# A change to a kernel

A Trainium2 kernel in Tile. Each change is traced through the code before it is run; then its result is given, and at the end why.

## The inputs

From the reference program:

~~~python
D_MODEL = 2048
BATCH = 1
SEQ = 256
DEPTH = 2
N_A = DEPTH // 2
N_B = DEPTH - N_A
POOL_WINDOWS = (2, 4, 8, 16)
N_POOL_GROUPS = len(POOL_WINDOWS)
POOL_GROUP_DIM = D_MODEL // N_POOL_GROUPS
QK_NOPE_DIM = 128
QK_ROPE_DIM = 64
V_HEAD_DIM = 128
N_HEADS = D_MODEL // V_HEAD_DIM
KV_LORA_RANK = D_MODEL // 4
Q_LORA_RANK = ((1536 * D_MODEL // 7168 + 127) // 128) * 128
Q_HEAD_DIM = QK_NOPE_DIM + QK_ROPE_DIM
SM_SCALE = Q_HEAD_DIM ** -0.5
ROPE_THETA = 10000.0
Q_BLOCK = 128
FFN_DIM = ((8 * D_MODEL // 3 + 255) // 256) * 256
N_MOD = 6
EPS = 1e-6
kernel_name = "yoco_pool_mla_adaln_trunk"
_drawn_inputs = setup_inputs
def setup_inputs(seed: int = 0) -> dict:
    key = jax.random.key(seed)
    ks = jax.random.split(key, 32)
    f32 = jnp.float32
    def nrm(k, shape, std):
        return jax.random.normal(k, shape, f32) * std
    def gain(k, shape):
        return 1.0 + 0.02 * jax.random.normal(k, shape, f32)
    D, F, H = D_MODEL, FFN_DIM, N_HEADS
    positions = (jax.random.randint(ks[2], (BATCH, 1), 0, 1024, dtype=jnp.int32)
                 + jnp.arange(SEQ, dtype=jnp.int32)[None, :])
    return {
        "x": nrm(ks[0], (BATCH, SEQ, D), 1.0),
        "c": nrm(ks[1], (BATCH, D), 1.0),
        "positions": positions,
        "mod_w": nrm(ks[3], (DEPTH, D, N_MOD * D), 0.5 * D ** -0.5),
        "mod_b": nrm(ks[4], (DEPTH, N_MOD * D), 0.02),
        "norm_mix": gain(ks[5], (DEPTH, D)),
        "norm_ffn": gain(ks[6], (DEPTH, D)),
        "pool_w": nrm(ks[7], (N_A, N_POOL_GROUPS, POOL_GROUP_DIM, POOL_GROUP_DIM), POOL_GROUP_DIM ** -0.5),
        "pool_scale": gain(ks[8], (N_A, D)),
        "kv_mod_w": nrm(ks[9], (D, 2 * D), 0.5 * D ** -0.5),
        "kv_mod_b": nrm(ks[10], (2 * D,), 0.02),
        "kv_in_norm": gain(ks[11], (D,)),
        "w_dkv": nrm(ks[12], (D, KV_LORA_RANK), D ** -0.5),
        "kv_norm": gain(ks[13], (KV_LORA_RANK,)),
        "w_uk": nrm(ks[14], (KV_LORA_RANK, H * QK_NOPE_DIM), KV_LORA_RANK ** -0.5),
        "w_uv": nrm(ks[15], (KV_LORA_RANK, H * V_HEAD_DIM), KV_LORA_RANK ** -0.5),
        "w_kr": nrm(ks[16], (D, QK_ROPE_DIM), D ** -0.5),
        "w_dq": nrm(ks[17], (N_B, D, Q_LORA_RANK), D ** -0.5),
        "q_norm": gain(ks[18], (N_B, Q_LORA_RANK)),
        "w_uq": nrm(ks[19], (N_B, Q_LORA_RANK, H * Q_HEAD_DIM), Q_LORA_RANK ** -0.5),
        "w_o": nrm(ks[20], (N_B, H * V_HEAD_DIM, D), (H * V_HEAD_DIM) ** -0.5),
        "ffn_gate": nrm(ks[21], (DEPTH, D, F), D ** -0.5),
        "ffn_up": nrm(ks[22], (DEPTH, D, F), D ** -0.5),
        "ffn_down": nrm(ks[23], (DEPTH, F, D), F ** -0.5),
        "final_norm": gain(ks[24], (D,)),
    }
def setup_inputs(seed=0):
    import zlib
    import numpy as np
    out = dict(_drawn_inputs(seed))
    spreads = {}
    factors = {'norm_mix': 8.0,
     'norm_ffn': 6.677,
     'pool_scale': 8.0,
     'kv_mod_b': 8.0,
     'kv_in_norm': 26.648,
     'kv_norm': 33.003,
     'q_norm': 26.88,
     'final_norm': 8.107}
    for name, (base, spread) in spreads.items():
        noise = np.random.default_rng([zlib.crc32(name.encode()), seed]).standard_normal(out[name].shape)
        drawn = base * np.exp(spread * noise) if base else spread * noise
        out[name] = __import__('jax').numpy.asarray(drawn.astype(out[name].dtype))
    for name, factor in factors.items():
        out[name] = (out[name] * factor).astype(out[name].dtype)
    return out
~~~

## The kernel

This version passes the check below.

~~~python
from contextlib import ExitStack, nullcontext
import numpy as np
import concourse.bass as bass
import concourse.tile as tile
from concourse import mybir
from concourse._compat import with_exitstack
F32 = mybir.dt.float32
F32R = mybir.dt.float32r
I32 = mybir.dt.int32
AF = mybir.ActivationFunctionType
ALU = mybir.AluOpType
AX = mybir.AxisListType
P = 128
T = 256
NT = T // P
D = 2048
KD = D // P
CH = 512
ND = D // CH
F = 5632
NF = F // CH
H = 16
NOPE = 128
ROPE = 64
HALF = ROPE // 2
QH = NOPE + ROPE
LORA = 512
KL = LORA // P
SCALE = QH ** -0.5
EPS = 1e-6
WINDOWS = (2, 4, 8, 16)
NEG = -1e30
MAGIC = 12582912.0
C_ID = 0
C_MASK = C_ID + P
C_SWAP = C_MASK + P
C_FREQ = C_SWAP + P
C_SIGN = C_FREQ + 1
C_END = C_SIGN + 1
BAND_W = T + P
FFN_STEPS = "p0 p1 t0 p2 t1 p3 t2 p4 p5 d0 t3 t4 p6 t5 d1 p7 t6 p8 t7 p9 t8 d2 p10 t9 t10 d3".split()
BEGUN = 5
GM_PE = (3, 8, KD - 2, KD - 1)
R_FFN0, R_MLA, R_FFN1 = 0.8, 0.6, 1.0
R_G0, R_G1 = 0, 0
LATE, MLA_LATE = 2, 16
V_C, V_NM, V_NF, V_KVIN, V_KVN, V_QN, V_END = 0, 16, 48, 80, 96, 100, 104
def shape_constants():
    con = np.zeros((P, C_END), np.float32)
    con[:, C_ID:C_ID + P] = np.eye(P, dtype=np.float32)
    q = np.arange(P)
    con[:, C_MASK:C_MASK + P] = np.where(q[None, :] <= q[:, None], 0.0, NEG)
    con[q, C_SWAP + (q ^ HALF)] = 1.0
    freq = (10000.0 ** (-np.arange(0, ROPE, 2, dtype=np.float64) / ROPE)).astype(np.float32)
    con[:, C_FREQ] = freq[q % HALF]
    con[:, C_SIGN] = np.where(q % ROPE < HALF, -1.0, 1.0)
    band = np.zeros((P, len(WINDOWS), BAND_W), np.float32)
    t = np.arange(T)
    for g, w in enumerate(WINDOWS):
        lag = t[None, :] - t[:, None]
        cnt = np.minimum(t + 1, w).astype(np.float32)
        full = np.where((lag >= 0) & (lag < w), np.float32(1.0) / cnt[None, :], np.float32(0.0))
        full = (full - np.eye(T, dtype=np.float32)).astype(np.float32)
        band[:, g, :T] = full[:P]
        band[:, g, T:] = full[P:, P:]
    return con, band.reshape(P, -1)
@with_exitstack
def tile_trunk(ctx: ExitStack, tc: tile.TileContext, a: dict, out: bass.AP):
    nc = tc.nc
    sync, act, dve, pe, pool = nc.sync, nc.scalar, nc.vector, nc.tensor, nc.gpsimd
    const = ctx.enter_context(tc.tile_pool(name="const", bufs=1))
    work = ctx.enter_context(tc.tile_pool(name="work", bufs=1))
    psum = ctx.enter_context(tc.tile_pool(name="psum", bufs=8, space=bass.MemoryType.PSUM))
    n_names = [0]
    def nm(s):
        n_names[0] += 1
        return f"{s}_{n_names[0]}"
    def raw_t(shape, dt=F32):
        return work.tile(shape, dt, tag="raw", bufs=6, name=nm("raw"))
    def hl_t(shape, dt=F32R):
        return work.tile(shape, dt, tag="hl", bufs=6, name=nm("hl"))
    def act_t(shape, dt=F32R):
        return work.tile(shape, dt, tag="act", bufs=8, name=nm("act"))
    def t2k(shape, dt=F32):
        return work.tile(shape, dt, tag="t2k", bufs=7, name=nm("t2k"))
    def small(shape, dt=F32, bufs=4):
        return work.tile(shape, dt, tag="sm", bufs=bufs, name=nm("sm"))
    def ps_t():
        return psum.tile([P, CH], F32, tag="ps", name=nm("ps"))
    con = const.tile([P, C_END], F32, name="con")
    sync.dma_start(con, a["con"])
    ident = con[:, C_ID:C_ID + P]
    mask = con[:, C_MASK:C_MASK + P]
    swap = con[:, C_SWAP:C_SWAP + P]
    ones = const.tile([P, P], F32, name="ones")
    pool.memset(ones, 1.0)
    mhalf = const.tile([P, NT], F32, name="mhalf")
    pool.memset(mhalf, -0.5)
    vrows = t2k([V_END, P])
    sync.dma_start(vrows[V_C:V_C + 16], a["c"].rearrange("b (r q) -> (b r) q", q=P))
    sync.dma_start(vrows[V_NM:V_NM + 32], a["norm_mix"].rearrange("l (r q) -> (l r) q", q=P))
    sync.dma_start(vrows[V_NF:V_NF + 32], a["norm_ffn"].rearrange("l (r q) -> (l r) q", q=P))
    sync.dma_start(vrows[V_KVIN:V_KVIN + 16], a["kv_in_norm"].rearrange("(r q) -> r q", q=P))
    sync.dma_start(vrows[V_KVN:V_KVN + 4], a["kv_norm"].rearrange("(r q) -> r q", q=P))
    sync.dma_start(vrows[V_QN:V_QN + 4], a["q_norm"].rearrange("l (r q) -> (l r) q", q=P))
    vps = ps_t()
    pe.transpose(vps[:, :V_END], vrows, ident[:V_END, :V_END])
    vcol = const.tile([P, V_END], F32, name="vcol")
    dve.tensor_copy(vcol, vps[:, :V_END])
    s_col = const.tile([P, KD], F32, name="s_col")
    act.activation(s_col, vcol[:, V_C:V_C + KD], AF.Silu)
    x = const.tile([P, NT, D], F32, name="x")
    cols = const.tile([P, 10, KD], F32, name="cols")
    class Part:
        def __init__(self, w, b, done):
            self.w, self.b, self.done, self.kt = w, b, done, 0
        def unit(self):
            if self.kt == 0:
                self.acc = work.tile([P, D], F32, tag="acc", bufs=2, name=nm("acc"))
                pool.memset(self.acc, 0.0)
                sync.dma_start(self.acc[0:1, :], self.b)
            r = raw_t([P, D])
            sync.dma_start(r, self.w[self.kt * P:(self.kt + 1) * P, :])
            self.add(r)
            self.kt += 1
            if self.kt == KD:
                self.done(self.acc)
        def add(self, r):
            dve.scalar_tensor_tensor(out=self.acc, in0=r, scalar=s_col[:, self.kt:self.kt + 1],
                                     in1=self.acc, op0=ALU.mult, op1=ALU.add)
    class SharedPart(Part):
        def add(self, r):
            if self.kt == 0:
                self.banks = [ps_t() for _ in range(ND)]
            if self.kt not in GM_PE:
                super().add(r)
                return
            if self.kt == KD - 2:
                for j in range(ND):
                    pe.matmul(self.banks[j], lhsT=ones, rhs=self.acc[:, j * CH:(j + 1) * CH], start=False, stop=False)
            rep = t2k([P, P])
            act.activation(rep, ones, AF.Copy, scale=s_col[:, self.kt:self.kt + 1])
            for j in range(ND):
                pe.matmul(self.banks[j], lhsT=rep, rhs=r[:, j * CH:(j + 1) * CH], start=self.kt == GM_PE[0],
                          stop=self.kt == KD - 1)
    class BlockPart:
        def __init__(self, w, b, col, done, shared):
            self.w, self.b, self.col, self.done, self.shared, self.kt = w, b, col, done, shared, 0
            self.banks = None
        def unit(self):
            pick = slice(self.col, self.col + CH)
            if self.kt == 0:
                self.acc = work.tile([P, 2, CH], F32, tag="acc", bufs=2, name=nm("acc"))
                pool.memset(self.acc, 0.0)
                sync.dma_start(self.acc[0:1], self.b.rearrange("o (i n) -> o i n", i=2)[:, :, pick])
                if self.shared:
                    self.banks = [ps_t() for _ in range(2)]
            r = raw_t([P, 2, 2, CH])
            rows = self.w[self.kt * P:(self.kt + 2) * P, :].rearrange("(k p) (i n) -> p k i n", p=P, i=2)
            for k in range(2):
                sync.dma_start(r[:, k], rows[:, k, :, pick])
            for k in range(2):
                s_ = s_col[:, self.kt + k:self.kt + k + 1]
                if self.shared and k == 1:
                    for i in range(2):
                        pe.matmul(self.banks[i][0:1, :], lhsT=s_, rhs=r[:, k, i, :], start=self.kt == 0,
                                  stop=self.kt == KD - 2)
                else:
                    dve.scalar_tensor_tensor(out=self.acc, in0=r[:, k], scalar=s_, in1=self.acc,
                                             op0=ALU.mult, op1=ALU.add)
            self.kt += 2
            if self.kt == KD:
                self.done(self.acc, self.banks)
    def to_cols(fin):
        def done(acc):
            pt = ps_t()
            for j in range(KD):
                pe.matmul(pt[:, j:j + 1], lhsT=acc[:, j * P:(j + 1) * P], rhs=ones[:, 0:1], start=True, stop=True)
            fin(pt[:, :KD])
        return done
    def shift_to(i):
        return to_cols(lambda pt: dve.tensor_copy(cols[:, i, :], pt))
    def scale_to(i, g):
        return to_cols(lambda pt: dve.scalar_tensor_tensor(
            out=cols[:, i, :], in0=pt, scalar=1.0, in1=vcol[:, g:g + KD], op0=ALU.add, op1=ALU.mult))
    gates = {}
    def gate_to(name):
        def done(acc):
            g = work.tile([P, D], F32, tag="gate", bufs=1, name=nm("gate"))
            for j in range(ND):
                pt = ps_t()
                js = slice(j * CH, (j + 1) * CH)
                pe.matmul(pt, lhsT=ones, rhs=acc[:, js], start=True, stop=True)
                act.activation(g[:, js], pt, AF.Copy)
            gates[name] = g
        return done
    def mod_part(l, i, done):
        cs = slice(i * D, (i + 1) * D)
        return Part(a["mod_w"][l][:, cs], a["mod_b"][l:l + 1, cs], done)
    def kv_part(i, done):
        cs = slice(i * D, (i + 1) * D)
        return Part(a["kv_mod_w"][:, cs], a["kv_mod_b"][None, cs], done)
    C_SM0, C_AM0, C_SF0, C_AF0, C_SKV, C_AKV, C_SM1, C_AM1, C_SF1, C_AF1 = range(10)
    background = []
    def push(part, units=KD):
        background.extend([part] * units)
    def pump(n):
        for _ in range(min(n, len(background))):
            background.pop(0).unit()
    def pump_to(left):
        pump(len(background) - left)
    rate, credit = [0.0], [0.0]
    def tick():
        credit[0] += rate[0]
        while credit[0] >= 1.0:
            credit[0] -= 1.0
            pump(1)
    def split(r, shape):
        tick()
        hi, lo = hl_t(shape), hl_t(shape)
        with tc.high_priority(offset=100):
            act.activation(hi, r, AF.Copy)
        with tc.high_priority(offset=100):
            dve.tensor_tensor(out=lo, in0=r, in1=hi.bitcast(F32), op=ALU.subtract)
        return hi, lo
    early = {}
    def w_unit(src):
        if repr(src) in early:
            return early.pop(repr(src))
        shape = [P, KL, src.shape[1]]
        r = raw_t(shape)
        sync.dma_start(r, src.rearrange("(k p) n -> p k n", p=P))
        return split(r, shape)
    def w_early(src):
        early[repr(src)] = w_unit(src)
    def mm3(dst, sh, sl, wh, wl, first, last):
        pe.matmul(dst, lhsT=sh, rhs=wl, start=first, stop=False)
        pe.matmul(dst, lhsT=sh, rhs=wh, start=False, stop=False)
        pe.matmul(dst, lhsT=sl, rhs=wh, start=False, stop=last)
    def proj_unit(banks, t_, hi, lo, first, last):
        order = [(k, tok) for k in range(KL) for tok in range(NT)]
        if last:
            order.sort(key=lambda o: o[1])
        for k, tok in order:
            ts_ = slice(tok * P, (tok + 1) * P)
            mm3(banks[tok], t_[:, 0, k, ts_], t_[:, 1, k, ts_], hi[:, k, :], lo[:, k, :],
                first and k == 0, last and k == KL - 1)
    def proj(src, tiles):
        banks = [ps_t() for _ in range(NT)]
        for u in range(len(tiles)):
            hi, lo = w_unit(src[u * CH:(u + 1) * CH, :])
            proj_unit(banks, tiles[u], hi, lo, u == 0, u == len(tiles) - 1)
        return banks
    ssq = [None]
    def stat_start():
        ssq[0] = work.tile([P, NT, ND], F32, tag="ssq", bufs=2, name=nm("ssq"))
    def stat_piece(tok, j):
        junk = work.tile([P, CH], mybir.dt.bfloat16, tag="junk", bufs=1, name=nm("junk"))
        act.activation(junk, x[:, tok, j * CH:(j + 1) * CH], AF.Square, accum_out=ssq[0][:, tok, j:j + 1])
    def rsqrt_mean(dst, ss, n):
        v = small([P, NT])
        dve.tensor_scalar(out=v, in0=ss, scalar1=1.0 / n, scalar2=EPS, op0=ALU.mult, op1=ALU.add)
        pool.tensor_tensor(out=dst, in0=v, in1=mhalf, op=ALU.pow)
    def stat_finish():
        with tc.high_priority(offset=2000):
            ss = small([P, NT])
            dve.tensor_reduce(out=ss, in_=ssq[0], axis=AX.X, op=ALU.add)
            rstd = work.tile([P, NT], F32, tag="rstd", bufs=2, name=nm("rstd"))
            rsqrt_mean(rstd, ss, D)
        return rstd
    def scaled(rstd, j):
        pieces = []
        for tok in range(NT):
            xr = t2k([P, CH])
            dve.tensor_scalar(out=xr, in0=x[:, tok, j * CH:(j + 1) * CH], scalar1=rstd[:, tok:tok + 1], scalar2=None,
                              op0=ALU.mult)
            pieces.append(xr)
        return pieces
    def diagonals(rstd):
        dg = t2k([P, NT, P])
        for tok in range(NT):
          with urgent():
            dve.tensor_scalar(out=dg[:, tok, :], in0=ident, scalar1=rstd[:, tok:tok + 1], scalar2=None, op0=ALU.mult)
        return dg
    def modulated(dg, j, targets):
        with urgent() if j == 0 else nullcontext():
            return modulated_(dg, j, targets)
    def modulated_(dg, j, targets):
        tiles = [act_t([P, 2, KL, T]) for _ in targets]
        for h2 in range(2):
            pt = ps_t().rearrange("p (k t) -> p k t", k=2)
            for kk in range(2):
                for tok in range(NT):
                    d0 = j * CH + (2 * h2 + kk) * P
                    pe.matmul(pt[:, kk, tok * P:(tok + 1) * P], lhsT=x[:, tok, d0:d0 + P], rhs=dg[:, tok, :],
                              start=True, stop=True)
            for (ca, cb), t_ in zip(targets, tiles):
                for kk in range(2):
                    k = 2 * h2 + kk
                    scale, bias = (cols[:, i, j * KL + k:j * KL + k + 1] for i in (ca, cb))
                    full = t2k([P, T])
                    act.activation(full, pt[:, kk, :], AF.Identity, scale=scale, bias=bias)
                    act.activation(t_[:, 0, k, :], full, AF.Copy)
                    dve.tensor_tensor(out=t_[:, 1, k, :], in0=full, in1=t_[:, 0, k, :].bitcast(F32), op=ALU.subtract)
        return tiles
    def urgent():
        return tc.high_priority(offset=2000)
    def add_gated(bank, g, tok, j, stat):
        with urgent() if stat else nullcontext():
            add_gated_(bank, g, tok, j, stat)
    def add_gated_(bank, g, tok, j, stat):
        js = slice(j * CH, (j + 1) * CH)
        t_ = t2k([P, CH])
        dve.tensor_tensor(out=t_, in0=bank, in1=g[:, js], op=ALU.mult)
        dve.tensor_tensor(out=x[:, tok, js], in0=x[:, tok, js], in1=t_, op=ALU.add)
        if stat:
            stat_piece(tok, j)
    GATE, UP = range(2)
    def ffn_weights(l):
        return a["ffn_gate"][l], a["ffn_up"][l], a["ffn_down"][l]
    class Begun:
        def __init__(self, w, c, held):
            self.w, self.c, self.held, self.part = w[:, c * CH:(c + 1) * CH], c, held, None
        def block(self, j, t_):
            if not self.held or j == 0:
                self.banks = [ps_t() for _ in range(NT)]
            hi, lo = w_unit(self.w[j * CH:(j + 1) * CH, :])
            ends = not self.held
            proj_unit(self.banks, t_, hi, lo, ends or j == 0, ends or j == ND - 1)
            if not self.held:
                for tok in range(NT):
                    if j == 0:
                        act.activation(self.part[:, tok, :], self.banks[tok], AF.Copy)
                    else:
                        dve.tensor_tensor(out=self.part[:, tok, :], in0=self.banks[tok], in1=self.part[:, tok, :],
                                          op=ALU.add)
        def result(self):
            return [self.banks[tok] if self.held else self.part[:, tok, :] for tok in range(NT)]
    def begin(l, chunks, held):
        begun = {}
        for c in chunks:
            begun[c] = [Begun(w, c, c in held) for w in ffn_weights(l)[:2]]
            if c not in held:
                both = act_t([P, 2, NT, CH], F32)
                for i in range(2):
                    begun[c][i].part = both[:, i]
        return begun
    def ffn(l, hT, gate_name, begun, then, last_piece=None):
        wd = ffn_weights(l)[2]
        mids, nat, groups = {}, {}, [[0, 1, 2], [3, 4, 5], [6, 7, 8], [9, 10]]
        group_end = {g[-1]: g for g in groups}
        def project(c, which):
            if c in begun:
                begun[c][which].block(ND - 1, hT[ND - 1])
                return begun[c][which].result()
            return proj(ffn_weights(l)[which][:, c * CH:(c + 1) * CH], hT)
        def transposed(c):
            m = act_t([P, 2, KL, T])
            for tok in range(NT):
                pt = ps_t()
                for f in range(KL):
                    pe.transpose(pt[:, f * P:(f + 1) * P], nat[c][tok][:, f * P:(f + 1) * P], ident)
                v = pt.rearrange("p (f t) -> p f t", f=KL)
                ts_ = slice(tok * P, (tok + 1) * P)
                act.activation(m[:, 0, :, ts_], v, AF.Copy)
                dve.tensor_tensor(out=m[:, 1, :, ts_], in0=v, in1=m[:, 0, :, ts_].bitcast(F32), op=ALU.subtract)
            mids[c] = m
        def down(g):
            while gate_name not in gates:
                pump(1)
            last = g[-1] == NF - 1
            if last:
                stat_start()
            for j in range(ND):
                js = slice(j * CH, (j + 1) * CH)
                banks = [ps_t() for _ in range(NT)]
                for c in g:
                    hi, lo = w_unit(wd[c * CH:(c + 1) * CH, js])
                    proj_unit(banks, mids[c], hi, lo, c == g[0], c == g[-1])
                if last and j == ND - 1:
                    then()
                for tok in range(NT):
                    add_gated(banks[tok], gates[gate_name], tok, j, last)
                    if last and last_piece:
                        last_piece(tok, j)
        def project_chunk(c):
            gb = project(c, GATE)
            nat[c] = []
            for tok in range(NT):
                sg = t2k([P, CH])
                act.activation(sg, gb[tok], AF.Silu)
                nat[c].append(sg)
            ub = project(c, UP)
            for tok in range(NT):
                dve.tensor_tensor(out=nat[c][tok], in0=ub[tok], in1=nat[c][tok], op=ALU.mult)
        for step in FFN_STEPS:
            {"p": project_chunk, "t": transposed, "d": lambda i: down(groups[i])}[step[0]](int(step[1:]))
        return stat_finish()
    cos_t = const.tile([P, T], F32, name="cos_t")
    sin_t = const.tile([P, T], F32, name="sin_t")
    def rope_tables():
        pos_i = t2k([P, T], I32)
        sync.dma_start(pos_i, a["positions"][0:1, :].to_broadcast([P, T]))
        ang = t2k([P, T])
        dve.tensor_copy(ang, pos_i)
        dve.tensor_scalar(out=ang, in0=ang, scalar1=con[:, C_FREQ:C_FREQ + 1], scalar2=None, op0=ALU.mult)
        two_pi = 2.0 * np.pi
        parts, rest = [], two_pi
        for bits in (4, 11, 19):
            c_ = float(np.floor(rest * 2.0 ** bits) / 2.0 ** bits)
            parts.append(c_)
            rest -= c_
        parts.append(float(rest))
        kk = t2k([P, T])
        for unit in (65536.0, 1.0):
            dve.tensor_scalar(out=kk, in0=ang, scalar1=1.0 / (two_pi * unit), scalar2=MAGIC, op0=ALU.mult, op1=ALU.add)
            dve.tensor_scalar(out=kk, in0=kk, scalar1=MAGIC, scalar2=None, op0=ALU.subtract)
            for c_ in parts:
                dve.scalar_tensor_tensor(out=ang, in0=kk, scalar=-c_ * unit, in1=ang, op0=ALU.mult, op1=ALU.add)
        angc = t2k([P, T])
        dve.tensor_scalar(out=angc, in0=ang, scalar1=float(np.pi / 2), scalar2=None, op0=ALU.add)
        dve.tensor_scalar(out=kk, in0=angc, scalar1=float(np.pi), scalar2=-two_pi, op0=ALU.is_gt, op1=ALU.mult)
        dve.tensor_tensor(out=angc, in0=angc, in1=kk, op=ALU.add)
        for t_ in (ang, angc):
            dve.tensor_scalar(out=t_, in0=t_, scalar1=3.1415925, scalar2=-3.1415925, op0=ALU.min, op1=ALU.max)
        act.activation(cos_t, angc, AF.Sin)
        act.activation(sin_t, ang, AF.Sin)
        dve.tensor_scalar(out=sin_t, in0=sin_t, scalar1=con[:, C_SIGN:C_SIGN + 1], scalar2=None, op0=ALU.mult)
    def rope_start(bank):
        t_ = t2k([P, 2, T])
        act.activation(t_[:, 0, :], bank, AF.Copy)
        return t_
    def rope_end(t_, dsts):
        pt = ps_t()
        pe.matmul(pt[:, :T], lhsT=swap, rhs=t_[:, 0, :], start=True, stop=True)
        dve.tensor_tensor(out=t_[:, 1, :], in0=pt[:, :T], in1=sin_t, op=ALU.mult)
        dve.tensor_tensor(out=t_[:, 0, :], in0=t_[:, 0, :], in1=cos_t, op=ALU.mult)
        for rows, dst in dsts:
            dve.tensor_tensor(out=dst, in0=t_[rows, 0, :], in1=t_[rows, 1, :], op=ALU.add)
    for tok in range(NT):
        sync.dma_start(x[:, tok, :], a["x"][0, tok * P:(tok + 1) * P, :])
    band = hl_t([P, len(WINDOWS), BAND_W], F32)
    sync.dma_start(band, a["band"].rearrange("p (g n) -> p g n", g=len(WINDOWS)))
    psc = hl_t([P, D], F32)
    stat_start()
    for tok in range(NT):
        for j in range(ND):
            stat_piece(tok, j)
    rstd = stat_finish()
    push(mod_part(0, 0, shift_to(C_SM0)))
    push(mod_part(0, 1, scale_to(C_AM0, V_NM)))
    pump(KD)
    flat = hl_t([P, len(WINDOWS), T], F32)
    pooled = [act_t([P, 2, KL, T], F32) for _ in range(2)]
    for g in range(ND):
        pieces = scaled(rstd, g)
        pt = ps_t()
        pe.matmul(pt[:, :T], lhsT=ones, rhs=band[:, g, :T], start=True, stop=False)
        pe.matmul(pt[:, P:T], lhsT=ones, rhs=band[:, g, T:], start=False, stop=True)
        act.activation(flat[:, g, :], pt[:, :T], AF.Copy)
        for h2 in range(2):
            pt = ps_t().rearrange("p (k t) -> p k t", k=2)
            for i in range(2):
                ks = slice((2 * h2 + i) * P, (2 * h2 + i + 1) * P)
                pe.matmul(pt[:, i, :], lhsT=pieces[0][:, ks], rhs=band[:, g, :T], start=True, stop=False)
                pe.matmul(pt[:, i, P:T], lhsT=pieces[1][:, ks], rhs=band[:, g, T:], start=False, stop=True)
            act.activation(pooled[g // 2][:, g % 2, 2 * h2:2 * h2 + 2, :], pt, AF.Copy)
    rope_tables()
    pump(KD)
    wp = []
    for g in range(ND):
        wp.append(act_t([P, KL, CH], F32))
        sync.dma_start(wp[g], a["pool_w"][0, g].rearrange("(k p) n -> p k n", p=P))
    ps_row = t2k([P, CH])
    for j in range(ND):
        sync.dma_start(ps_row[j * 32:j * 32 + 1, :], a["pool_scale"][0:1, j * CH:(j + 1) * CH])
    for j in range(ND):
        pt = ps_t()
        pe.matmul(pt, lhsT=ones[j * 32:j * 32 + 1, :], rhs=ps_row[j * 32:j * 32 + 1, :], start=True, stop=True)
        act.activation(psc[:, j * CH:(j + 1) * CH], pt, AF.Copy)
    cs = slice(2 * D, 3 * D)
    gm = SharedPart(a["mod_w"][0][:, cs], a["mod_b"][0:1, cs], None)
    def gm_done(acc):
        g = work.tile([P, D], F32, tag="gate", bufs=1, name=nm("gate"))
        for j in range(ND):
            js = slice(j * CH, (j + 1) * CH)
            dve.tensor_tensor(out=g[:, js], in0=gm.banks[j], in1=psc[:, js], op=ALU.mult)
        gates["pool"] = g
    gm.done = gm_done
    push(gm)
    y = [act_t([P, D], F32) for _ in range(NT)]
    for g in range(ND):
        d_ = pooled[g // 2][:, g % 2]
        for k in range(KL):
            kt = g * KL + k
            sh = t2k([P, T])
            act.activation(sh, flat[:, g, :], AF.Copy, scale=cols[:, C_SM0, kt:kt + 1])
            dve.scalar_tensor_tensor(out=d_[:, k, :], in0=d_[:, k, :], scalar=cols[:, C_AM0, kt:kt + 1], in1=sh,
                                     op0=ALU.mult, op1=ALU.add)
        for tok in range(NT):
            pt = ps_t()
            for k in range(KL):
                pe.matmul(pt, lhsT=d_[:, k, tok * P:(tok + 1) * P], rhs=wp[g][:, k, :], start=k == 0, stop=k == KL - 1)
            act.activation(y[tok][:, g * CH:(g + 1) * CH], pt, AF.Copy)
        pump(KD // ND)
    stat_start()
    for g in range(ND):
        for tok in range(NT):
            add_gated(y[tok][:, g * CH:(g + 1) * CH], gates["pool"], tok, g, True)
    rstd = stat_finish()
    def sf_block(l, j, cshift, cscale, shared=False):
        def done(acc, banks):
            pt = ps_t()
            rows = []
            if banks:
                for bank in banks:
                    rows.append(t2k([P, CH]))
                    act.activation(rows[-1][0:1, :], bank[0:1, :], AF.Copy)
            for i in range(2):
                for k in range(KL):
                    dst, ks = pt[:, i * KL + k:i * KL + k + 1], slice(k * P, (k + 1) * P)
                    pe.matmul(dst, lhsT=acc[:, i, ks], rhs=ones[:, 0:1], start=True, stop=not rows)
                    if rows:
                        pe.matmul(dst, lhsT=rows[i][0:1, ks], rhs=ones[0:1, 0:1], start=False, stop=True)
            js = slice(j * KL, (j + 1) * KL)
            g0 = V_NF + l * KD + j * KL
            dve.tensor_copy(cols[:, cshift, js], pt[:, :KL])
            dve.scalar_tensor_tensor(out=cols[:, cscale, js], in0=pt[:, KL:2 * KL], scalar=1.0,
                                     in1=vcol[:, g0:g0 + KL], op0=ALU.add, op1=ALU.mult)
        cs = slice(3 * D, 5 * D)
        return BlockPart(a["mod_w"][l][:, cs], a["mod_b"][l:l + 1, cs], j * CH, done, shared)
    def start_ffn(l, rstd, cshift, cscale, late):
        dg = diagonals(rstd)
        begun = begin(l, range(BEGUN), (0,))
        hT = []
        for j in range(ND):
            hT += modulated(dg, j, [(cscale, cshift)])
            if j < ND - 1:
                todo = KD // 2 if j + 1 >= ND - late else 0
                for n, (c, which) in enumerate((c, w) for c in begun for w in (GATE, UP)):
                    begun[c][which].block(j, hT[j])
                    if todo:
                        pump(1)
                        todo -= 1
                pump(todo)
        return hT, begun
    for j in range(ND):
        push(sf_block(0, j, C_SF0, C_AF0, j == 0), KD // 2)
    pump(KD // 2)
    push(mod_part(0, 5, gate_to("ffn0")))
    push(kv_part(0, shift_to(C_SKV)))
    push(kv_part(1, scale_to(C_AKV, V_KVIN)))
    push(mod_part(1, 0, shift_to(C_SM1)))
    push(mod_part(1, 1, scale_to(C_AM1, V_NM + KD)))
    push(mod_part(1, 2, gate_to("mla")))
    for j in range(ND):
        push(sf_block(1, j, C_SF1, C_AF1), KD // 2)
    push(mod_part(1, 5, gate_to("ffn1")))
    L1_MLA, L1_FFN = KD + 2 * KD + KD, LATE * (KD // 2) + KD
    hT, begun = start_ffn(0, rstd, C_SF0, C_AF0, ND - 1)
    rate[0] = R_FFN0
    pump(R_G0)
    def then_attention():
        pump_to(L1_MLA + MLA_LATE)
        rate[0] = 0.0
        for j in range(2):
            w_early(a["w_dkv"][j * CH:(j + 1) * CH, :])
    rstd = ffn(0, hT, "ffn0", begun, then_attention)
    rate[0] = R_MLA
    dg = diagonals(rstd)
    hkv = [modulated(dg, j, [(C_AKV, C_SKV)])[0] for j in range(ND)]
    wkr = raw_t([P, KD, ROPE])
    sync.dma_start(wkr, a["w_kr"].rearrange("(k p) n -> p k n", p=P))
    wkr_h, wkr_l = hl_t([P, KD, 2, ROPE]), hl_t([P, KD, 2, ROPE])
    for i in range(2):
        act.activation(wkr_h[:, :, i, :], wkr, AF.Copy)
        dve.tensor_tensor(out=wkr_l[:, :, i, :], in0=wkr, in1=wkr_h[:, :, i, :].bitcast(F32), op=ALU.subtract)
    ckv = proj(a["w_dkv"], hkv)
    krb = ps_t()
    for k in range(KD):
        th, tl = (hkv[k // KL][:, i, k % KL, :] for i in range(2))
        wh, wl = (w[:, k].rearrange("p i n -> p (i n)") for w in (wkr_h, wkr_l))
        pe.matmul(krb[:, :T], lhsT=wl, rhs=th, start=k == 0, stop=False)
        pe.matmul(krb[:, :T], lhsT=wh, rhs=th, start=False, stop=False)
        pe.matmul(krb[:, :T], lhsT=wh, rhs=tl, start=False, stop=k == KD - 1)
    kr_t = rope_start(krb[:, :T])
    def latent(banks, g):
        ss = small([P, NT])
        for tok in range(NT):
            junk = work.tile([P, CH], mybir.dt.bfloat16, tag="junk", bufs=1, name=nm("junk"))
            act.activation(junk, banks[tok], AF.Square, accum_out=ss[:, tok:tok + 1])
        r = small([P, NT])
        rsqrt_mean(r, ss, LORA)
        t_ = act_t([P, 2, KL, T])
        nat = []
        for tok in range(NT):
            n_ = t2k([P, CH])
            dve.tensor_scalar(out=n_, in0=banks[tok], scalar1=r[:, tok:tok + 1], scalar2=None, op0=ALU.mult)
            nat.append(n_)
        for h2 in range(2):
            pt = ps_t().rearrange("p (k t) -> p k t", k=2)
            for kk in range(2):
                for tok in range(NT):
                    pe.transpose(pt[:, kk, tok * P:(tok + 1) * P],
                                 nat[tok][:, (2 * h2 + kk) * P:(2 * h2 + kk + 1) * P], ident)
            for kk in range(2):
                k = 2 * h2 + kk
                gcol = vcol[:, g + k:g + k + 1]
                act.activation(t_[:, 0, k, :], pt[:, kk, :], AF.Copy, scale=gcol)
                dve.scalar_tensor_tensor(out=t_[:, 1, k, :], in0=pt[:, kk, :], scalar=gcol,
                                         in1=t_[:, 0, k, :].bitcast(F32), op0=ALU.mult, op1=ALU.subtract)
        return t_
    ckvT = latent(ckv, V_KVN)
    KG = 4
    def keys_values(g):
        mem = act_t([P, 2 * KG * T], F32)
        kT = mem[:, :KG * T].rearrange("p (h t) -> p h t", h=KG)
        v = mem[:, KG * T:].rearrange("p (t n) -> p t n", t=NT)
        gs = slice(g * KG * P, (g + 1) * KG * P)
        hi, lo = w_unit(a["w_uk"][:, gs])
        head_T(kT, KG, lambda h, k: hi[:, k, h * P:(h + 1) * P], lambda h, k: lo[:, k, h * P:(h + 1) * P], ckvT)
        vb = proj(a["w_uv"][:, gs], [ckvT])
        for tok in range(NT):
            act.activation(v[:, tok, :], vb[tok], AF.Copy)
        return kT, v
    def head_T(dst, n, wh, wl, t_):
        for h0 in range(0, n, 2):
            pt = ps_t().rearrange("p (h t) -> p h t", h=2)
            for h in range(2):
                for k in range(KL):
                    pe.matmul(pt[:, h, :], lhsT=wl(h0 + h, k), rhs=t_[:, 0, k, :], start=k == 0, stop=False)
                    pe.matmul(pt[:, h, :], lhsT=wh(h0 + h, k), rhs=t_[:, 0, k, :], start=False, stop=False)
                    pe.matmul(pt[:, h, :], lhsT=wh(h0 + h, k), rhs=t_[:, 1, k, :], start=False, stop=k == KL - 1)
            act.activation(dst[:, h0:h0 + 2, :], pt, AF.Copy)
    kv = [keys_values(g) for g in range(H // KG - 1)]
    krT = const.tile([P, 2, T], F32, name="krT")
    pool.memset(krT, 0.0)
    rope_end(kr_t, [(slice(0, ROPE), krT[0:ROPE, 0, :]), (slice(ROPE, P), krT[ROPE:P, 1, :])])
    pump_to(L1_MLA)
    hmx = [modulated(dg, j, [(C_AM1, C_SM1)])[0] for j in range(ND)]
    cq = proj(a["w_dq"][0], hmx)
    kv.append(keys_values(H // KG - 1))
    cqT = latent(cq, V_QN)
    HG = 2
    w_uq = a["w_uq"][0]
    class Heads:
        pass
    def project_heads(g):
        o = Heads()
        n = HG * T
        if g % 2 == 0:
            q_mem[0] = act_t([P, 2, n + T], F32)
        mem = q_mem[0][:, g % 2, :]
        o.qT = mem[:, :n].rearrange("p (h t) -> p h t", h=HG)
        o.qrT = mem[:, n:]
        kT, v = kv[g * HG // KG]
        h0 = g * HG % KG
        o.kT, o.v = kT[:, h0:h0 + HG, :], v[:, :, h0 * P:(h0 + HG) * P]
        rq = raw_t([P, KL, HG * QH])
        sync.dma_start(rq, w_uq[:, g * HG * QH:(g + 1) * HG * QH].rearrange("(k p) n -> p k n", p=P))
        tick()
        q_h, q_l = ([t_[:, :KL * HG * NOPE].rearrange("p (k h n) -> p k h n", k=KL, h=HG),
                     t_[:, KL * HG * NOPE:].rearrange("p (k h n) -> p k h n", k=KL, h=HG)]
                    for t_ in (hl_t([P, KL * HG * QH]), hl_t([P, KL * HG * QH])))
        src = rq.rearrange("p k (h n) -> p k h n", h=HG)
        with tc.high_priority(offset=100):
            for i, ns in ((1, slice(NOPE, QH)), (0, slice(0, NOPE))):
                act.activation(q_h[i], src[:, :, :, ns], AF.Copy)
                dve.tensor_tensor(out=q_l[i], in0=src[:, :, :, ns], in1=q_h[i].bitcast(F32), op=ALU.subtract)
        qb = ps_t()
        for k in range(KL):
            wh, wl = (w[1][:, k].rearrange("p h n -> p (h n)") for w in (q_h, q_l))
            pe.matmul(qb[:, :T], lhsT=wl, rhs=cqT[:, 0, k, :], start=k == 0, stop=False)
            pe.matmul(qb[:, :T], lhsT=wh, rhs=cqT[:, 0, k, :], start=False, stop=False)
            pe.matmul(qb[:, :T], lhsT=wh, rhs=cqT[:, 1, k, :], start=False, stop=k == KL - 1)
        t_ = rope_start(qb[:, :T])
        head_T(o.qT, HG, lambda h, k: q_h[0][:, k, h, :], lambda h, k: q_l[0][:, k, h, :], cqT)
        def finish():
            rope_end(t_, [(slice(0, P), o.qrT)])
        o.finish = finish
        return o
    def probabilities(o, h):
        sp = ps_t()
        kTh, qTh = o.kT[:, h, :], o.qT[:, h, :]
        kr, qr = krT[:, h, :], o.qrT
        pe.matmul(sp[:, 0:P], lhsT=qTh[:, 0:P], rhs=kTh[:, 0:P], start=True, stop=False)
        pe.matmul(sp[:, 0:P], lhsT=qr[:, 0:P], rhs=kr[:, 0:P], start=False, stop=True)
        pe.matmul(sp[:, P:3 * P], lhsT=qTh[:, P:T], rhs=kTh, start=True, stop=False)
        pe.matmul(sp[:, P:3 * P], lhsT=qr[:, P:T], rhs=kr, start=False, stop=True)
        s_ = t2k([P, 3, P])
        act.activation(s_[:, 1, :], sp[:, P:2 * P], AF.Copy, scale=SCALE)
        for b in (0, 2):
            dve.scalar_tensor_tensor(out=s_[:, b, :], in0=sp[:, b * P:(b + 1) * P], scalar=SCALE, in1=mask,
                                     op0=ALU.mult, op1=ALU.add)
        nmx = small([P, 3])
        dve.tensor_reduce(out=nmx, in_=s_, axis=AX.X, op=ALU.max, negate=True)
        dve.tensor_tensor(out=nmx[:, 1:2], in0=nmx[:, 1:2], in1=nmx[:, 2:3], op=ALU.min)
        ls = small([P, NT])
        act.activation(s_[:, 0, :], s_[:, 0, :], AF.Exp, bias=nmx[:, 0:1], accum_out=ls[:, 0:1])
        act.activation(s_[:, 1:3, :], s_[:, 1:3, :], AF.Exp, bias=nmx[:, 1:2], accum_out=ls[:, 1:2])
        rl = small([P, NT])
        dve.reciprocal(rl, ls)
        act.activation(s_[:, 0, :], s_[:, 0, :], AF.Copy, scale=rl[:, 0:1])
        dve.tensor_scalar(out=s_[:, 1:3, :], in0=s_[:, 1:3, :], scalar1=rl[:, 1:2], scalar2=None, op0=ALU.mult)
        return s_
    def turned(s_):
        pp = ps_t()
        for b in range(3):
            pe.transpose(pp[:, b * P:(b + 1) * P], s_[:, b, :], ident)
        pT = t2k([P, 3 * P])
        act.activation(pT, pp[:, :3 * P], AF.Copy)
        return pT
    def weighted(o, pT, ob, h):
        hs = slice(h * P, (h + 1) * P)
        pe.matmul(ob[:, h, :], lhsT=o.v[:, 0, hs], rhs=pT[:, 0:T], start=True, stop=False)
        pe.matmul(ob[:, h, P:T], lhsT=o.v[:, 1, hs], rhs=pT[:, T:3 * P], start=False, stop=True)
    q_mem = [None]
    oT = []
    def output(g, o, probs):
        if g % 2 == 0:
            oT.append(act_t([P, 2, KL, T]))
        ob = ps_t().rearrange("p (h t) -> p h t", h=HG)
        for h in range(HG):
            weighted(o, probs[h], ob, h)
        hs = slice((g % 2) * HG, (g % 2 + 1) * HG)
        act.activation(oT[-1][:, 0, hs, :], ob, AF.Copy)
        dve.tensor_tensor(out=oT[-1][:, 1, hs, :], in0=ob, in1=oT[-1][:, 0, hs, :].bitcast(F32), op=ALU.subtract)
    pairs = H // HG
    heads = [project_heads(g) for g in range(2)]
    for o in heads:
        o.finish()
    late = None
    for g in range(pairs + 1):
        if g < pairs:
            probs = [probabilities(heads[g], h) for h in range(HG)]
        if late:
            turn = [turned(s_) for s_ in late]
        if g + 2 < pairs:
            heads.append(project_heads(g + 2))
        if late:
            output(g - 1, heads[g - 1], turn)
        if g + 2 < pairs:
            heads[-1].finish()
        late = probs
    pump_to(min(len(background), 4 * (KD // 2) + KD))
    stat_start()
    for j in range(ND):
        ob = proj(a["w_o"][0][:, j * CH:(j + 1) * CH], oT)
        if j == ND - 2:
            rate[0] = 0.0
            pump_to(L1_FFN)
        if j == ND - 1:
            for w in ffn_weights(1)[:2]:
                w_early(w[0:CH, 0:CH])
        for tok in range(NT):
            add_gated(ob[tok], gates["mla"], tok, j, True)
    rstd = stat_finish()
    hT, begun = start_ffn(1, rstd, C_SF1, C_AF1, LATE)
    rate[0] = R_FFN1
    pump(R_G1)
    fn = act_t([P, D], F32)
    ends = []
    def last_piece(tok, j):
        js = slice(j * CH, (j + 1) * CH)
        if not ends:
            ends.extend(act_t([P, D], F32) for _ in range(NT))
            sync.dma_start(fn, a["final_norm"][None, :].to_broadcast([P, D]))
        dve.tensor_tensor(out=ends[tok][:, js], in0=x[:, tok, js], in1=fn[:, js], op=ALU.mult)
    rstd = ffn(1, hT, "ffn1", begun, lambda: None, last_piece)
    for tok in range(NT):
        for half in range(2):
            hs = slice(half * D // 2, (half + 1) * D // 2)
            r_ = rstd[:, tok:tok + 1]
            if half == 0:
                act.activation(ends[tok][:, hs], ends[tok][:, hs], AF.Copy, scale=r_)
            else:
                dve.tensor_scalar(out=ends[tok][:, hs], in0=ends[tok][:, hs], scalar1=r_, scalar2=None, op0=ALU.mult)
            sync.dma_start(out[0, tok * P:(tok + 1) * P, hs], ends[tok][:, hs])
_INS = ["x", "c", "positions", "mod_w", "mod_b", "norm_mix", "norm_ffn", "pool_w", "pool_scale", "kv_mod_w", "kv_mod_b",
        "kv_in_norm", "w_dkv", "kv_norm", "w_uk", "w_uv", "w_kr", "w_dq", "q_norm", "w_uq", "w_o", "ffn_gate", "ffn_up",
        "ffn_down", "final_norm"]
def kernel(**inputs):
    import concourse.bacc as bacc
    from concourse.bass_utils import run_bass_kernel_spmd
    nc = bacc.Bacc("TRN2", target_bir_lowering=False, num_devices=1, dynamic_dma_scratch_size=1024)
    con, band = shape_constants()
    arrays, aps = {}, {}
    for name, v in [(n, inputs[n]) for n in _INS] + [("con", con), ("band", band)]:
        v = np.ascontiguousarray(v)
        arrays[f"in_{name}_dram"] = v
        aps[name] = nc.dram_tensor(f"in_{name}_dram", v.shape, mybir.dt.from_np(v.dtype), kind="ExternalInput").ap()
    out = nc.dram_tensor("out_0_dram", (1, T, D), F32, kind="ExternalOutput").ap()
    with tile.TileContext(nc) as tc:
        tile_trunk(tc, aps, out)
    r = run_bass_kernel_spmd(nc, [arrays], core_ids=[0])
    return r.results[0]["out_0_dram"]
~~~

## The check

Each version is built for the chip and then run in the instruction-level simulator with its race detector on. The run must end, and the outputs must be finite and agree with the reference within bounds. A version can fail by a data race, a semaphore race, a deadlock, NaN or inf, wrong values, a read of memory that it has not written, or a refusal by the build. The simulator fills memory that was never written with NaN and refuses most reads of bytes that still belong to an earlier tile. Tile gives a tile its slot at its first write; tiles of one tag take their slots in the order in which the code first writes them, while other ready work may be reordered; a deadlock over slots is found when the kernel is built. The race detector takes semaphore waits and drains, with what follows from them, as order. Queue order serves between TensorE's matmuls and transposes, except in the row-tile case below; on another engine it does not order a compute instruction's write after an earlier compute instruction's read, whatever the distance. It also counts as data races, when nothing orders them, two engines on one PSUM bank and 32-partition quadrant, reads included; two matmuls from different row tiles of one tiling mode into one bank and quadrant; and two Pool instructions in which different Q7 cores both read or both write the same 16 partitions, the cores being counted from each operand's start partition. A wait on an engine's compute instruction covers its earlier compute instructions. Most reads of SBUF or PSUM bytes last written under another tensor's name are refused, padding included.

## Change 1, to the kernel above

~~~diff
--- before.py
+++ after.py
@@ -41,9 +41,8 @@
 FFN_STEPS = "p0 p1 t0 p2 t1 p3 t2 p4 p5 d0 t3 t4 p6 t5 d1 p7 t6 p8 t7 p9 t8 d2 p10 t9 t10 d3".split()
 BEGUN = 5
 GM_PE = (3, 8, KD - 2, KD - 1)
-R_FFN0, R_MLA, R_FFN1 = 0.8, 0.6, 1.0
-R_G0, R_G1 = 0, 0
-LATE, MLA_LATE = 2, 16
+G0_UNITS, G1_UNITS = 18, 18
+LATE, MLA_LATE, WO_LATE = 2, 10, 8
 V_C, V_NM, V_NF, V_KVIN, V_KVN, V_QN, V_END = 0, 16, 48, 80, 96, 100, 104
 def shape_constants():
     con = np.zeros((P, C_END), np.float32)
@@ -207,14 +206,17 @@
     def pump(n):
         for _ in range(min(n, len(background))):
             background.pop(0).unit()
-    def pump_to(left):
-        pump(len(background) - left)
-    rate, credit = [0.0], [0.0]
+    rate, credit, goal = [0.0], [0.0], [10 ** 6]
     def tick():
         credit[0] += rate[0]
         while credit[0] >= 1.0:
             credit[0] -= 1.0
-            pump(1)
+            if len(background) > goal[0]:
+                pump(1)
+    def plan(left, units):
+        pump(len(background) - goal[0])
+        goal[0], credit[0] = left, 0.0
+        rate[0] = (len(background) - left) / units if units else 0.0
     def split(r, shape):
         tick()
         hi, lo = hl_t(shape), hl_t(shape)
@@ -345,7 +347,7 @@
                 for i in range(2):
                     begun[c][i].part = both[:, i]
         return begun
-    def ffn(l, hT, gate_name, begun, then, last_piece=None):
+    def ffn(l, hT, gate_name, begun, after_gate, then, last_piece=None):
         wd = ffn_weights(l)[2]
         mids, nat, groups = {}, {}, [[0, 1, 2], [3, 4, 5], [6, 7, 8], [9, 10]]
         group_end = {g[-1]: g for g in groups}
@@ -365,9 +367,10 @@
                 act.activation(m[:, 0, :, ts_], v, AF.Copy)
                 dve.tensor_tensor(out=m[:, 1, :, ts_], in0=v, in1=m[:, 0, :, ts_].bitcast(F32), op=ALU.subtract)
             mids[c] = m
-        def down(g):
-            while gate_name not in gates:
-                pump(1)
+        def down(i):
+            g = groups[i]
+            if i == 0:
+                plan(*after_gate)
             last = g[-1] == NF - 1
             if last:
                 stat_start()
@@ -394,7 +397,7 @@
             for tok in range(NT):
                 dve.tensor_tensor(out=nat[c][tok], in0=ub[tok], in1=nat[c][tok], op=ALU.mult)
         for step in FFN_STEPS:
-            {"p": project_chunk, "t": transposed, "d": lambda i: down(groups[i])}[step[0]](int(step[1:]))
+            {"p": project_chunk, "t": transposed, "d": down}[step[0]](int(step[1:]))
         return stat_finish()
     cos_t = const.tile([P, T], F32, name="cos_t")
     sin_t = const.tile([P, T], F32, name="sin_t")
@@ -556,17 +559,16 @@
     for j in range(ND):
         push(sf_block(1, j, C_SF1, C_AF1), KD // 2)
     push(mod_part(1, 5, gate_to("ffn1")))
-    L1_MLA, L1_FFN = KD + 2 * KD + KD, LATE * (KD // 2) + KD
+    n_ffn1, n_blocks, n_mix = KD, KD // 2, KD
+    n_late = n_ffn1 + LATE * n_blocks
+    n_all = n_ffn1 + ND * n_blocks + n_mix
     hT, begun = start_ffn(0, rstd, C_SF0, C_AF0, ND - 1)
-    rate[0] = R_FFN0
-    pump(R_G0)
+    plan(n_all + 4 * KD, G0_UNITS)
     def then_attention():
-        pump_to(L1_MLA + MLA_LATE)
-        rate[0] = 0.0
+        plan(n_all + MLA_LATE, 0)
         for j in range(2):
             w_early(a["w_dkv"][j * CH:(j + 1) * CH, :])
-    rstd = ffn(0, hT, "ffn0", begun, then_attention)
-    rate[0] = R_MLA
+    rstd = ffn(0, hT, "ffn0", begun, (n_all + MLA_LATE, 82), then_attention)
     dg = diagonals(rstd)
     hkv = [modulated(dg, j, [(C_AKV, C_SKV)])[0] for j in range(ND)]
     wkr = raw_t([P, KD, ROPE])
@@ -636,7 +638,7 @@
     krT = const.tile([P, 2, T], F32, name="krT")
     pool.memset(krT, 0.0)
     rope_end(kr_t, [(slice(0, ROPE), krT[0:ROPE, 0, :]), (slice(ROPE, P), krT[ROPE:P, 1, :])])
-    pump_to(L1_MLA)
+    plan(n_all - n_mix - WO_LATE, 14)
     hmx = [modulated(dg, j, [(C_AM1, C_SM1)])[0] for j in range(ND)]
     cq = proj(a["w_dq"][0], hmx)
     kv.append(keys_values(H // KG - 1))
@@ -742,13 +744,12 @@
         if g + 2 < pairs:
             heads[-1].finish()
         late = probs
-    pump_to(min(len(background), 4 * (KD // 2) + KD))
+    plan(n_late, 14)
     stat_start()
     for j in range(ND):
         ob = proj(a["w_o"][0][:, j * CH:(j + 1) * CH], oT)
         if j == ND - 2:
-            rate[0] = 0.0
-            pump_to(L1_FFN)
+            plan(n_late, 0)
         if j == ND - 1:
             for w in ffn_weights(1)[:2]:
                 w_early(w[0:CH, 0:CH])
@@ -756,8 +757,7 @@
             add_gated(ob[tok], gates["mla"], tok, j, True)
     rstd = stat_finish()
     hT, begun = start_ffn(1, rstd, C_SF1, C_AF1, LATE)
-    rate[0] = R_FFN1
-    pump(R_G1)
+    plan(0, G1_UNITS)
     fn = act_t([P, D], F32)
     ends = []
     def last_piece(tok, j):
@@ -766,7 +766,7 @@
             ends.extend(act_t([P, D], F32) for _ in range(NT))
             sync.dma_start(fn, a["final_norm"][None, :].to_broadcast([P, D]))
         dve.tensor_tensor(out=ends[tok][:, js], in0=x[:, tok, js], in1=fn[:, js], op=ALU.mult)
-    rstd = ffn(1, hT, "ffn1", begun, lambda: None, last_piece)
+    rstd = ffn(1, hT, "ffn1", begun, (0, 0), lambda: None, last_piece)
     for tok in range(NT):
         for half in range(2):
             hs = slice(half * D // 2, (half + 1) * D // 2)
~~~

### Trace

1. The diff, hunk by hunk.
 - Constants: `R_*` go; `G0_UNITS, G1_UNITS = 18, 18`, `MLA_LATE` 16 to 10, and `WO_LATE = 8` arrive.
 - `pump_to` goes. `tick()` now pumps only while `len(background) > goal[0]`, and `plan(left, units)` is new. These decide where background weight units (tags `raw`, `acc`, `gate`, tile `cols`) are emitted.
 - `ffn` gains `after_gate`; `down(i)` calls `plan(*after_gate)` at i == 0 in place of `while gate_name not in gates`.
 - The step table passes `down` directly.
 - Around `start_ffn(0, ...)`: new counts `n_*` before it, and after it `plan(n_all + 4 * KD, G0_UNITS)`, and `plan(n_all + MLA_LATE, 0)` in `then_attention`; `rate[0] = R_MLA` goes.
 - Before `hmx`: `pump_to(L1_MLA)` becomes `plan(n_all - n_mix - WO_LATE, 14)`.
 - Around `w_o`: `plan(n_late, 14)`, then `plan(n_late, 0)`.
 - Second FFN: `plan(0, G1_UNITS)` and `(0, 0)` as `after_gate`.
 No shape, engine or operand changes; only emission order does.

2. Queue contents. The four `sf_block(0, ...)` pushes give 32 units and `pump(KD // 2)` removes 8, leaving 24. Then come ffn0 gate 16, kv shift 16, kv scale 16, `C_SM1` 16, `C_AM1` 16, mla gate 16, sf1 blocks 32, ffn1 gate 16. The total is 168. `start_ffn(0, ..., ND - 1)` sets `todo` to 8 at j = 0, 1, 2, so 24 go and 144 remain. `rate` is 0.0 there, so `tick` adds nothing. `n_all` = 16 + 4·8 + 16 = 64, which is mla gate, sf1 blocks and ffn1 gate.

3. First plan. `pump(len(background) - goal[0])` is `pump(144 - 1000000)`. Does a negative count misbehave? `range(min(n, len(background)))` with negative n is empty, so nothing happens. The goal becomes 144 - 16 = 128 and the rate 16/18.

4. Is `gates["ffn0"]` set before `down(0)` reads it? Splits before d0 number 10 for the begun chunks p0 to p4 (one `block` per matrix) and 8 for p5, so 18 ticks. Float rounding could leave one unit over. `plan(*after_gate)` then pumps `len - 128`, which finishes that part, and `done` sets the gate. The removed loop is replaced. The `gate` tag has one slot; the pool gate's last reads are in the `add_gated` calls emitted earlier, so the slot can be freed.

5. Rest of FFN 0. `plan(74, 82)` gives rate (128 - 74)/82 = 0.66. Ticks from d0 on are 12 (d0), 8 (p6), 12 (d1), 24 (p7 to p9), 12 (d2), 8 (p10), 8 (d3): 84. The `len(background) > goal[0]` guard stops at 74. `then()` calls `plan(74, 0)`, which pumps down to 74, leaves the goal at 74 and sets the rate to 0.0. The mla gate has not started, so the single `gate` slot is undisturbed while `gates["ffn0"]` is in use.

6. What do 74 remaining units mean? 128 − 32 = 96 once both kv parts end, 80 once `C_SM1` ends, and 64 once `C_AM1` ends. At 74 the part `mod_part(1, 1, scale_to(C_AM1, V_NM + KD))` has run 6 of 16 units. Its `done`, the only writer of `cols[:, C_AM1, :]`, runs only when `self.kt == KD`. `hkv` uses `C_AKV` and `C_SKV`, both complete, so that read closes.

7. Do the remaining 10 units run before `hmx`? Between `then_attention` and `hmx` the splits are the two `w_early` calls, the other two `w_dkv` units, and the units of `keys_values(0)` to `keys_values(2)`. Each calls `tick()`, but `credit[0] += rate[0]` adds 0.0, and the guard `74 > 74` is false as well. None of these pumps.

8. Does the new `plan` at `hmx` pump them, as `pump_to(L1_MLA)` did with 64? Its first line is `pump(len(background) - goal[0])`, which uses the old goal: 74 − 74 = 0. Only then does it set `goal[0]` = 64 − 16 − 8 = 40 and `rate[0]` = 34/14 = 2.43. So no unit is emitted there either.

9. The next line is `hmx = [modulated(dg, j, [(C_AM1, C_SM1)])[0] for j in range(ND)]`. `modulated_` contains no `split` and no `tick`. It issues `act.activation(full, pt[:, kk, :], AF.Identity, scale=scale, bias=bias)` with `scale` = `cols[:, 7, j*KL+k : ...]`. The shift row 6 was written when its part ended at 80. Row 7 has no writer yet in program order. `cols` is a `const` tile with one buffer and no memset; each `shift_to`, `scale_to` or `sf_block` writes only its own row. So row 7 holds bytes nothing has written.

10. Could Tile reorder the later write ahead of this read? The write comes from `done` during `cq = proj(a["w_dq"][0], hmx)`: after four ticks credit is 9.71 and 9 units have run, so the tenth comes in the following `keys_values(3)`. It is traced after all the `hmx` reads, so it is tracked as a write after reads and must follow them. Reordering cannot help; the read comes first on every schedule.

11. Remaining places, briefly. From 74 to 40 over 14 ticks (4 in `cq`, 2 in `keys_values(3)`, 8 heads with 6 of them in the loop) the mla gate finishes at 48, and `plan(n_late, 14)` pumps to 40 before any `gates["mla"]` read. That closes. `n_late` = 32, and the `plan(n_late, 0)` at ND − 2 brings the queue there, after the last sf1 blocks needed first. `start_ffn(1, ..., LATE)` pumps 16, leaving 16. `plan(0, 18)` sees 16 − 32 and pumps none, then runs at 16/18; `plan(0, 0)` at `down(0)` completes `gates["ffn1"]`. That closes too.

12. Weighing. Gates, goals and the single `gate` slot hold. The fault is certain: the `hmx` activations take as scale a row of `cols` that is 10 units short of being written. The simulator's fill there is NaN, so NaN would follow downstream if the read were let through, but the first event is the read of unwritten memory itself. Forecast: a read of never-written memory, with NaN as the neighbouring way it may be reported.

Verdict before the run: it reads memory that it has not written, or goes out of bounds (chance of passing: 3 in 100).

### Result

The version read memory that it had not written, or went out of bounds.

~~~text
RuntimeError: Attempt to read data for sbuf tensor cols_84 (id: 13) accessed memory that's uninitialized
~~~

## Trying a fix

Step 9 found it: the uninitialized tensor `cols_84` is the `cols` tile, whose row 7 (`C_AM1`) lacks its last 10 units at `hmx`. The repair must plan the goal `n_all` after FFN 0, where `rate[0] = R_MLA` was dropped; the later `plan` then enforces 64.

~~~diff
--- before.py
+++ after.py
@@ -570,4 +570,5 @@
             w_early(a["w_dkv"][j * CH:(j + 1) * CH, :])
     rstd = ffn(0, hT, "ffn0", begun, (n_all + MLA_LATE, 82), then_attention)
+    plan(n_all, 8)
     dg = diagonals(rstd)
     hkv = [modulated(dg, j, [(C_AKV, C_SKV)])[0] for j in range(ND)]
~~~

The added plan sets goal 64 and rate 10/8. Two `w_dkv` ticks and six from three `keys_values` calls emit the 10 units, so row 7 is written before `hmx`; any remainder would be pumped by the next plan. That plan then spreads 24 units over 14 ticks, finishing the mla gate at 48. No tile is added; a slot deadlock from the moved units is the remaining risk, and a small one. Chance of passing: 92 in 100.

The patched version passed the check.

The run passed, which confirms that the added plan gets `C_AM1` written before `hmx`; the patched version was not run on a chip. The patch cures the fault. It gives up nothing of the change: 10 of the 34 units move ahead of `hmx`, and 24 remain for the 14 ticks after it. The code shows no other place to mend. The counts in the try hold. Its "must" is too strict: any change that emits the 10 units before `hmx` would serve.

## Why change 1 failed

The rule is the check's, as the message bears out: a read such as this one needs an earlier write in the code, since Tile keeps a later write behind the reads traced before it.

Before the change, `pump_to(L1_MLA)` took its target as an argument and emitted down to it before the `hmx` line was traced. `plan` pumps at once only down to the previous goal; its own goal is approached by the ticks that follow and is enforced by the next `plan`. A consumer is safe only if a pump or ticks that come before the consumer have emitted its producer's last unit.

By the code a chip is harmed too: `hmx` would be scaled by whatever lay in row 7 (not run).

The trace in hindsight. The forecast was right. Step 8 decided it, by seeing that `plan` pumps to the old goal before setting the new one; step 6 supplied the missing units and step 9 the reader. Recounted: 168 and 144 queued units, 18 ticks before d0, 84 from d0 on, 6 of 16 units run, rate 34/14, and the tenth unit in `keys_values(3)`. Step 10 opens by placing the `done` write during `cq`, while its own count puts the tenth unit, and so `done`, in `keys_values(3)`; either way the write follows the `hmx` reads, so the verdict stands. Step 9 gives each `sf_block` a single row; its `done` writes parts of two rows, a shift row and a scale row, and neither is row 7, so this too leaves the verdict. The result settles step 12's doubt between an uninitialized read and NaN: the read itself was refused. The patched version passed, which agrees with the closing of the gates and goals in steps 4, 5 and 11.

To carry over. When a change replaces pumping to a target with a plan that only drains to the previous goal, check for each consumer that its producer's last unit is emitted before it, using the goal in force at that call and counting the ticks that come before the consumer.
